# A change to a kernel

A Trainium2 kernel in raw Bass for eight cores. Each change is traced through the code before it is run; then its result is given, and at the end why.

## The inputs

From the reference program:

~~~python
D_MODEL = 1024
BATCH = 1
SEQ = 512
DEPTH = 1
CHUNK = 64
EPS = 1e-6
NEG_INF = -1e30
SSD_EXPAND = 2
D_SSD = SSD_EXPAND * D_MODEL
SSD_HEAD_DIM = 64
SSD_HEADS = D_SSD // SSD_HEAD_DIM
SSD_GROUPS = 4
SSD_STATE = 128
CONV_K = 4
CONV_DIM = D_SSD + 2 * SSD_GROUPS * SSD_STATE
ATTN_HEAD_DIM = 64
ATTN_HEADS = D_MODEL // ATTN_HEAD_DIM
ATTN_KV_HEADS = 4
ROPE_DIM = ATTN_HEAD_DIM // 4
ROPE_THETA = 500000.0
IDX_HEADS = 8
IDX_DIM = 64
DSA_MAX_TOPK = 256
QBLOCK = 128
IN_SIZES = (D_SSD, CONV_DIM, SSD_HEADS,
            ATTN_HEADS * ATTN_HEAD_DIM, ATTN_KV_HEADS * ATTN_HEAD_DIM, ATTN_KV_HEADS * ATTN_HEAD_DIM,
            IDX_HEADS * IDX_DIM, IDX_DIM, IDX_HEADS,
            D_MODEL, D_MODEL)
IN_DIM = sum(IN_SIZES)
PEER_HEADS = 8
PEER_TOPK = 16
N_KEYS = 128
N_EXPERTS = N_KEYS * N_KEYS
PEER_DKEY = 128
PEER_BLOCK = 128
kernel_name = "hybrid_ssd_dsa_peer_adaln_block"
~~~

The reference program's inputs, by name, type and shape, before any split over the cores:

~~~text
x: float32 [1, 512, 1024]
c: float32 [1, 1024]
positions: int32 [1, 512]
w_ada: float32 [1, 1024, 6144]
b_ada: float32 [1, 6144]
g_norm1: float32 [1, 1024]
g_norm2: float32 [1, 1024]
w_in: float32 [1, 1024, 9320]
conv_w: float32 [1, 4, 3072]
conv_b: float32 [1, 3072]
dt_bias: float32 [1, 32]
a_log: float32 [1, 32]
d_skip: float32 [1, 32]
g_ssd: float32 [1, 2048]
q_norm_g: float32 [1, 64]
k_norm_g: float32 [1, 64]
w_ssd_br: float32 [1, 2048, 1024]
w_attn_br: float32 [1, 1024, 1024]
w_out: float32 [1, 1024, 1024]
w_peer_q: float32 [1, 1024, 1024]
peer_subkeys: float32 [1, 8, 2, 128, 64]
peer_u: float32 [1, 16384, 1024]
peer_v: float32 [1, 16384, 1024]
~~~

## The kernel

This version passes the check below. Parts that the changes do not touch are left out, as marked.

~~~python
from contextlib import ExitStack
from itertools import islice
import numpy as np
import concourse.bass as bass
from concourse import mybir
P = 128
CORES = 8
T, D = 512, 1024
OWN = T // CORES
OWN0 = T - OWN
NT, NK = T // P, D // P
EPS = 1e-6
BIG = 1e30
SSD_H, SSD_P, SSD_G, SSD_N = 32, 64, 4, 128
D_SSD = SSD_H * SSD_P
NY = D_SSD // P
GH = SSD_H // SSD_G
NX = (D_SSD + 2 * SSD_G * SSD_N) // P
CONV_K = 4
AH, KVH, DH = 16, 4, 64
HH = AH // 2
IH = 8
TOPK = 128
ROT = 8
ROPE_THETA = 500000.0
PH, PK, NKEYS = 8, 16, 128
QH = PH // 2
C_Z, C_XS, C_B, C_C, C_DT = 0, 2048, 4096, 4608, 5120
C_Q, C_K, C_QI, C_KI, C_WI, C_G = 5152, 6176, 6688, 7200, 7264, 7272
NSMALL = SSD_H + DH + IH
CW = 512
UW = 1024
RING = 8
AC = 512
THIRD = 2 * D
SLOTS = QH * PK
TWO_PI = 2 * np.pi
# ... lines 38 to 40 left out
MAGIC = 12582912.0
PI_F = 3.1415925
OWN_PRODUCTS = ("z0", "z1", "gs", "ga")
ROW_TILES = (3, 8, 12)
ROWS_IN = (2, 2, 2, 1, 1, 3, 2, 3, 2, 3, 3, 3, 3, 0, 0, 0)
ROWS_TO = [2 + sum(ROWS_IN[:t]) for t in range(NY + 1)]
ROW_BLOCKS = (("U", 0), ("U", 1), ("V", 0), ("U", 2), ("V", 1), ("U", 3), ("V", 2), ("V", 3))
GATHERS = [(n, PK * j + i) for n, j in ROW_BLOCKS for i in range(PK)]
GATHER_AT = {g: i for i, g in enumerate(GATHERS)}
FIRST_ROUNDS = 6
ATTN0 = 6
TP_BANK = (2, 3, 4, 5, 6, 4, 5, 6, 7)
OUT_UNITS = [(n, j) for n in range(2) for j in (0, 2, 1, 3)]
def unit_names():
    u = []
    for k in range(NK // 2):
        u += [("ada0", 4 * k + i) for i in range(4)] + [("kv", k)]
    rows = iter([("row", j) for j in range(4 * NK)])
    tiles = iter([("b", j) for j in range(4)] + [(f"xs{b}", j) for b in range(SSD_G) for j in range(4)])
    u += [("qi", j) for j in range(4)] + [next(tiles)] + [("q", j) for j in range(4)] + [next(tiles)] + [("q", j) for j in range(4, 8)]
    u += [("c", 0), ("c", 1), next(tiles), ("c", 2), ("c", 3), next(tiles), next(tiles), next(rows), next(tiles), next(rows)]
    for t in range(NY):
        own = OWN_PRODUCTS[t // 4]
        u += list(islice(tiles, 1)) + [(own, 2 * (t % 4)), (own, 2 * (t % 4) + 1)] + list(islice(rows, ROWS_IN[t]))
    u += [("br_a", j) for j in range(8)] + [("br_s", j) for j in range(16)]
    u += [("out", 4 * n + j) for n, j in OUT_UNITS] + [("pq", j) for j in range(8)]
    return u
EARLY = [("br_a", 7), ("out", OUT_UNITS[0][1])]
SIDE = EARLY + [("br_s", j) for j in range(11, 16)]
ALL_UNITS = unit_names()
KV_UNITS = [u for u in ALL_UNITS if u[0] == "kv"]
UNITS = [u for u in ALL_UNITS if u not in SIDE and u not in KV_UNITS]
UNIT_AT = {n: i for i, n in enumerate(UNITS)}
VEC_ORDER = {u: i for i, u in enumerate(u for u in UNITS if u[0] == "ada0")}
ROW_ORDER = {u: i for i, u in enumerate(u for u in UNITS if u[0] == "row")}
SPLIT = {u: i for i, u in enumerate(u for u in UNITS if u[0] == "b" or u[0].startswith("xs"))}
PE_UNITS = [u for u in ALL_UNITS if u not in SPLIT and u not in VEC_ORDER and u not in ROW_ORDER and u not in KV_UNITS]
LAST = {u[0]: u for u in PE_UNITS}
PE_ORDER = {u: i for i, u in enumerate(u for u in PE_UNITS if LAST[u[0]] != u)}
PACK = (("b_ada", 2 * NK), ("g1", NK), ("mask", T), ("conv_w", NX * CONV_K), ("conv_b", NX), ("dt_bias", SSD_H), ("a_log", SSD_H),
        ("d_skip", SSD_H), ("q_g", DH), ("k_g", DH), ("mask_t", NT), ("pos", NT + 1))
PACK_AT = [(n, sum(w for _, w in PACK[:i]), w) for i, (n, w) in enumerate(PACK)]
PACK_W = sum(w for _, w in PACK)
PACK_1 = 3 * NK + T
class Steps:
    def __init__(self, eng, sem):
        self.eng, self.sem, self.n = eng, sem, 0
    def __call__(self, ins):
        ins.then_inc(self.sem, 1)
        self.n += 1
        return ins
    def wait(self, behind=0):
        if self.n > behind:
            self.eng.wait_ge(self.sem, self.n - behind)
def build(nc, A):
    F, R, U32, I32 = mybir.dt.float32, mybir.dt.float32r, mybir.dt.uint32, mybir.dt.int32
    ALU, ACT, AX = mybir.AluOpType, mybir.ActivationFunctionType, mybir.AxisListType
    BASE = 16512
    KB = 1024
    def at(name, shape, kb, dt=F):
        return nc.alloc_sbuf_tensor_at(name, shape, dt, offset=BASE + int(kb * KB))
    cpos = [64 * KB]
    def const(name, shape, dt=F):
        n = 4 * int(np.prod(shape[1:]))
        t = nc.alloc_sbuf_tensor_at(name, shape, dt, offset=BASE + cpos[0])
        cpos[0] += (n + 31) // 32 * 32
        assert cpos[0] <= 85 * KB, name
        return t
    hTh, hTl = at("hTh", [P, NK, T], 0, R), at("hTl", [P, NK, T], 16, R)
    ring = at("ring", [P, RING, UW], 32)
    ident, ones, tri, after = const("ident", [P, P]), const("ones", [P, P]), const("tri", [P, P]), const("after", [P, P])
    fold = const("fold", [P, P])
    eps = const("eps", [P, 1])
    iota16 = const("iota16", [P, PK])
    mod, cT = const("mod", [P, NK, 2]), const("cT", [P, NK])
    part, a1 = const("part", [P, 2, 2]), const("a1", [P, NK])
    pack = const("pack", [P, PACK_W])
    field = {n: pack[:, o:o + w] for n, o, w in PACK_AT}
    bada, g1 = field["b_ada"].rearrange("p (k i) -> p k i", i=2), field["g1"]
    convw, convb = field["conv_w"].rearrange("p (m k) -> p m k", k=CONV_K), field["conv_b"]
    dtb, alog, dskip, qg, kg = (field[n] for n in ("dt_bias", "a_log", "d_skip", "q_g", "k_g"))
    maskt, mask, posi = field["mask_t"], field["mask"], field["pos"].bitcast(I32)
    gssd = const("gssd", [P, D_SSD // 2])
    posf = const("posf", [P, NT + 1])
    h_last = const("h_last", [P, NK, P])
    cosT, sinT = const("cosT", [P, NT + 1, ROT]), const("sinT", [P, NT + 1, ROT])
    wS, eacs = const("wS", [P, NT, SSD_H]), const("eacs", [P, SSD_H // 2])
    wi = const("wi", [P, IH // 2])
    side0 = nc.alloc_sbuf_tensor_at("side0", [P, UW], F, offset=BASE + cpos[0])
    dt, ad, w_small = const("dt", [P, NT, SSD_H]), const("ad", [P, NT, SSD_H]), const("w_small", [P, NK, NSMALL])
    sm = const("sm", [P, 96])
    xT = at("xT", [P, NK, T], 85)
    kvw = at("kvw", [P, len(KV_UNITS), UW], 182)
    acc = at("acc", [P, 2, AC // 2], 133)
    cTz = at("cTz", [P, NK, 32], 143)
    xsq = at("xsq", [P, NK, T], 101)
    rms = at("rms", [P, T], 149)
    xdec = at("xdec", [P, NT, CW], 85)
    btok = at("btok", [P, NT, SSD_G, SSD_N], 101)
    bT = at("bT", [P, SSD_G, T], 109)
    cacc, xsl = at("cacc", [P, 2, T], 93), at("xsl", [P, 2, T], 97)
    yT = at("yT", [P, NY, OWN], 125)
    rows1 = at("rows1", [P, 2, CW], 129)
    gt1, sh2 = rows1[:, 0], rows1[:, 1]
    whi = at("whi", [P, 2, UW], 117, R)
    wlo = [at("wlo0", [P, UW], 137, R), at("wlo1", [P, UW], 145, R)]
    ada = [at("ada0", [P, UW], 133), at("ada1", [P, UW], 113)]
    st = at("st", [P, CW], 141)
    mT = at("mT", [P, SSD_H, OWN], 149)
    kk = at("kk", [P, NT, KVH + 1, DH], 157)
    qq = at("qq", [P, HH + IH // 2, DH], 162)
    vt = at("vt", [P, NT, KVH * DH], 165)
    kT = at("kT", [P, 2, T], 169)
    kiT = at("kiT", [P, T], 175)
    qT = at("qT", [P, HH // 2, P], 173)
    qiT = at("qiT", [P, 2, P], 177)
    mb = at("mb", [P, T], 180)
    y = at("y", [P, D_SSD // 2], 182)
    z = at("z", [P, D_SSD // 2], 186)
    rr = at("rr", [P, SSD_H, OWN], 182)
    gs, ga = at("gs", [P, CW], 190), at("ga", [P, CW], 192)
    attn = at("attn", [P, HH * DH], 194)
    ctok = at("ctok", [P, CW], 192)
    cacC = at("cacC", [P, SSD_G, OWN], 190)
    adz = at("adz", [P, 2 * NT - 1, SSD_H], 143)
    cC = at("cC", [P, SSD_G, OWN], 206)
    cbm = at("cbm", [P, SSD_G, OWN], 192)
    hsq = at("hsq", [P, NT * KVH + HH, DH], 196)
    rot = at("rot", [P, 4, 32, ROT], 202)
    spl = at("spl", [P, 4, P], 141)
    rl = at("rl", [P, 4, T], 149)
    sco, work = at("sco", [P, T], 196), at("work", [P, T], 198)
    selm, eqm, cum = at("selm", [P, T], 200), at("eqm", [P, T], 202), at("cum", [P, T], 204)
    pm, pexp, pts = at("pm", [P, 2, T], 196), at("pexp", [P, 2, T], 200), at("pts", [P, 2, NT, P], 109)
    ytmp, ysq = at("ytmp", [P, CW], 204), at("ysq", [P, CW], 204)
    rows2 = at("rows2", [P, 4, CW], 157)
    sc2, gt2, g2, xh = (rows2[:, i] for i in range(4))
    attnT = at("attnT", [P, 4, P], 194)
    side = [at("side1", [P, UW], 175), side0] + [at(f"side{2 + i}", [P, UW], kb) for i, kb in enumerate((109, 165, 169, 196, 200))]
    mg, mgt, mgT = at("mg", [P, CW], 173), at("mgt", [P, CW], 175), at("mgT", [P, 4, P], 178)
    x1, h2h, h2T = at("x1", [P, CW], 165), at("h2h", [P, CW], 167), at("h2T", [P, 4, P], 169)
    x1sq = at("x1sq", [P, CW], 171)
    gh, gT, sh2T = at("gh", [P, CW], 180), at("gT", [P, 4, P], 190), at("sh2T", [P, 4, P], 192)
    subk = at("subk", [P, PH, NKEYS], 149)
    pq, pqT = at("pq", [P, CW], 171), at("pqT", [P, QH, P], 173)
    sc = at("sc", [P, QH, 2, NKEYS], 182)
    h2 = at("h2", [P, D], 186)
    cand, eqa = at("cand", [P, PK, PK], 190), at("eqa", [P, PK, PK], 191)
    v8, i8 = at("v8", [P, QH, 2, PK], 193), at("i8", [P, QH, 2, PK], 193.5, U32)
    if8 = at("if8", [P, QH, 2, PK], 197.5)
    sv, ci = at("sv", [P, QH, PK], 194.25), at("ci", [P, QH, PK], 194.5, U32)
    cab, cabf = at("cab", [P, 2, 8], 194.75, U32), at("cabf", [P, 2, 8], 195)
    sel, idxf = at("sel", [P, 2, 8], 195.25), at("idxf", [P, SLOTS], 195.5)
    idx = at("idx", [P, SLOTS], 196, U32)
    gsm = at("gsm", [P, QH, 4], 196.25)
    gex, dots, gel, coef = (at(n, [P, SLOTS], 196.5 + 0.25 * i) for i, n in enumerate(("gex", "dots", "gel", "coef")))
    place = at("place", [P, 8, OWN], 198)
    outh = at("outh", [P, CW], 200)
    row_kb = [4 * i for i in range(8)] + [85 + 4 * i for i in range(11)] + [32 + 4 * i for i in range(RING)]
    rows = [at(f"row{i}", [P, D], kb) for i, kb in enumerate(row_kb)]
    NB, OVER_RING = len(row_kb), len(row_kb) - RING
    ctx = ExitStack()
    with ctx:
        bank = [ctx.enter_context(nc.psum_tensor(f"bank{i}", [P, 512], F)) for i in range(8)]
        def sem(name):
            return ctx.enter_context(nc.semaphore(name))
        unit_in = [sem(f"unit_in{i}") for i in range(RING)]
        row_in = [sem(f"row_in{i}") for i in range(NB)]
        c_in, x_in, subk_in = sem("c_in"), [sem(f"x_in{i}") for i in range(NK // 2)], sem("subk_in")
        first_in, small_in = sem("first_in"), sem("small_in")
        unit_used, ada_used = sem("unit_used"), sem("ada_used")
        act_step, dve_step, pool_step = sem("act_step"), sem("dve_step"), sem("pool_step")
        consts_made, cond_done, mod_mm, mod_out = sem("consts_made"), sem("cond_done"), sem("mod_mm"), sem("mod_out")
        ada_out, x_scaled = sem("ada_out"), sem("x_scaled")
        kv_hi, kv_lo = sem("kv_hi"), sem("kv_lo")
        late_in, row_mm, row_out, row_added = sem("late_in"), sem("row_mm"), sem("row_out"), sem("row_added")
        row_scaled, h_hi = sem("row_scaled"), sem("h_hi")
        h_lo, w_hi, w_lo = sem("h_lo"), sem("w_hi"), sem("w_lo")
        sq_done, sq_pair, ssq_done, mean_done = sem("sq_done"), sem("sq_pair"), sem("ssq_done"), sem("mean_done")
        root_done, h_ready = sem("root_done"), sem("h_ready")
        kv_done, kv_out, small_done, small_out = sem("kv_done"), sem("kv_out"), sem("small_done"), sem("small_out")
        qi_done, qi_out, q_done, q_out = sem("qi_done"), sem("qi_out"), sem("q_done"), sem("q_out")
        rope_arg, rope_done, k_ready, q_ready = sem("rope_arg"), sem("rope_done"), sem("k_ready"), sem("q_ready")
        sp_dve, sp_act, ad_done = sem("sp_dve"), sem("sp_act"), sem("ad_done")
        c_done, c_first, c_conv, c_ready = sem("c_done"), sem("c_first"), sem("c_conv"), sem("c_ready")
        tile_done, tile_first, conv_done, silu_done = sem("tile_done"), sem("tile_first"), sem("conv_done"), sem("silu_done")
        suf_done, suf_exp, seg_done, seg_exp = sem("suf_done"), sem("suf_exp"), sem("seg_done"), sem("seg_exp")
        cb_done, m_done, w_done = sem("cb_done"), sem("m_done"), sem("w_done")
        tp_done, tp_out = sem("tp_done"), sem("tp_out")
        ix_done, rl_done, ixs_done, fold_done, ixm_done = sem("ix_done"), sem("rl_done"), sem("ixs_done"), sem("fold_done"), sem("ixm_done")
        xt_done, xt_out, st_done, st_out, yo_done, y_out = sem("xt_done"), sem("xt_out"), sem("st_done"), sem("st_out"), sem("yo_done"), sem("y_out")
        own_done, own_out = sem("own_done"), sem("own_out")
        s_done, negmax, exp_done, pt_done = sem("s_done"), sem("negmax"), sem("exp_done"), sem("pt_done")
        pt_out, pv_done, attn_done = sem("pt_out"), sem("pv_done"), sem("attn_done")
        yz_done, ysq_done, yn_done = sem("yz_done"), sem("ysq_done"), sem("yn_done")
        yt_done, yt_out = sem("yt_done"), sem("yt_out")
        brs_done, bra_done, mg_done, quarters_done = sem("brs_done"), sem("bra_done"), sem("mg_done"), sem("quarters_done")
        quarters_out = sem("quarters_out")
        o_done, x1_done, x1_sq, ss2_done = sem("o_done"), sem("x1_done"), sem("x1_sq"), sem("ss2_done")
        h2_done, h2f_done, h2_out = sem("h2_done"), sem("h2f_done"), sem("h2_out")
        pq_done, pq_out, pqt_done, pqt_out = sem("pq_done"), sem("pq_out"), sem("pqt_done"), sem("pqt_out")
        sc_done, sc_out = sem("sc_done"), sem("sc_out")
        idx_ready, side_in, gexp_done, dot_done = sem("idx_ready"), sem("side_in"), sem("gexp_done"), sem("dot_done")
        gelu_done, coef_done = sem("gelu_done"), sem("coef_done")
        placed, row_used, out_made, out_done = sem("placed"), sem("row_used"), sem("out_made"), sem("out_done")
        block = ctx.enter_context(nc.Block())
        N_LATE = 3
        product_done = {"qi": (qi_done, 1), "q": (q_done, 1), "c": (c_done, 1),
                        "br_s": (brs_done, 2), "br_a": (bra_done, 1), "out": (o_done, 1)}
        for b, name in enumerate(OWN_PRODUCTS):
            product_done[name] = (own_done, b + 1)
        def unit(u):
            if u in KV_UNITS:
                return kvw[:, u[1]]
            return side[SIDE.index(u)][:] if u in SIDE else ring[:, UNIT_AT[u] % RING]
        def wait_unit(eng, u):
            if u in SIDE:
                eng.wait_ge(side_in, 16 * len(SIDE))
                return
            if u in KV_UNITS:
                eng.wait_ge(x_in[u[1]], 32)
                return
            i = UNIT_AT[u]
            eng.wait_ge(unit_in[i % RING], 16 * (i // RING + 1))
        def lo_hi(t, h):
            return t[64 * h:64 * h + 64]
        @block.sync
        def _(sp):
            sp.dma_start(cT[:], A["cT"]).then_inc(c_in, 16)
            def load(i):
                if i >= RING:
                    old = UNITS[i - RING]
                    if old in VEC_ORDER:
                        sp.wait_ge(ada_used, VEC_ORDER[old] + 1)
                    elif old in ROW_ORDER:
                        sp.wait_ge(row_added, ROW_ORDER[old] + 1)
                    elif old in SPLIT:
                        sp.wait_ge(w_lo, SPLIT[old] + 1)
                    elif old in PE_ORDER:
                        sp.wait_ge(unit_used, PE_ORDER[old] + 1)
                    else:
                        sp.wait_ge(*product_done[old[0]])
                sp.dma_start(ring[:, i % RING], A["units"][i]).then_inc(unit_in[i % RING], 16)
            x3 = A["xT"].rearrange("p (k t) -> p k t", k=NK)
            for k in range(0, NK, 2):
                sp.dma_start(xT[:, k:k + 2], x3[:, k:k + 2]).then_inc(x_in[k // 2], 16)
            for i in range(2):
                load(i)
            sp.dma_start(pack[:, 0:PACK_1], A["pack"][:, 0:PACK_1]).then_inc(first_in, 16)
            def load_kv(j):
                sp.wait_ge(x_in[j], 16)
                sp.dma_start(kvw[:, j], A["kv"][j]).then_inc(x_in[j], 16)
            load_kv(0)
            early = UNIT_AT["ada0", 2 * NK - 1] + 1
            for i in range(2, early):
                load(i)
                if i % 4 == 3 and i > 4:
                    load_kv(i // 4)
                if i == 7:
                    sp.wait_ge(c_in, 16)
                    sp.dma_start(pack[:, PACK_1:], A["pack"][:, PACK_1:]).then_inc(c_in, 16)
            sp.dma_start(w_small[:], A["w_small"].rearrange("p (k c) -> p k c", k=NK)).then_inc(small_in, 16)
            for i in range(early, len(UNITS)):
                if UNITS[i] == ("z0", 0):
                    sp.wait_ge(tp_out, 5)
                    sp.dma_start(gssd[:], A["g_ssd"]).then_inc(late_in, 16)
                    sp.dma_start(rows1[:], A["rows1"].rearrange("p (r c) -> p r c", r=2)).then_inc(late_in, 16)
                    sp.dma_start(rows2[:], A["rows2"].rearrange("p (r c) -> p r c", r=4)).then_inc(late_in, 16)
                if UNITS[i] == ("xs2", 0):
                    sp.wait_ge(tp_out, 9)
                    sp.wait_ge(ix_done, 4)
                    sp.wait_ge(cb_done, 1)
                    sp.wait_ge(w_done, 1)
                    for n in range(len(EARLY)):
                        sp.dma_start(side[n][:], A["side"][n]).then_inc(side_in, 16)
                if UNITS[i] == ("br_a", 2):
                    sp.wait_ge(pv_done, HH)
                    for n in range(len(EARLY), len(SIDE)):
                        sp.dma_start(side[n][:], A["side"][n]).then_inc(side_in, 16)
                if UNITS[i] == ("pq", 0):
                    sp.wait_ge(y_out, SSD_G)
                    sp.dma_start(subk[:], A["subkeys"].rearrange("p (h n) -> p h n", n=NKEYS)).then_inc(subk_in, 16)
# ... lines 323 to 345 left out
            def low_part(u):
                m = SPLIT[u]
                pool.wait_ge(w_hi, m + 1)
                pool.tensor_tensor(wlo[m % 2][:], unit(u), whi[:, m % 2].bitcast(F), ALU.subtract).then_inc(w_lo, 1)
# ... lines 350 to 385 left out
        def _(act):
# ... lines 387 to 397 left out
            def high_part(u):
                m = SPLIT[u]
                wait_unit(act, u)
                if m >= 2:
                    act.wait_ge(tile_done, m - 1)
                elif m:
                    act.wait_ge(kv_done, NK // 2 - 1 + NT)
                else:
                    act.wait_ge(kv_done, NK // 2 - 1)
                act.activation(whi[:, m % 2], unit(u), ACT.Copy).then_inc(w_hi, 1)
            tile_unit = list(SPLIT)
            def kv_high(j):
                wait_unit(act, ("kv", j))
                if j >= 2:
                    act.wait_ge(kv_done, j - 1)
                act.activation(whi[:, j % 2], unit(("kv", j)), ACT.Copy).then_inc(kv_hi, 1)
            def high(k):
                act.wait_ge(h_ready, k + 1)
                act.activation(hTh[:, k], xT[:, k], ACT.Copy).then_inc(h_hi, 1)
# ... lines 417 to 458 left out
            def first_tap(n):
                m = NY + n if n < 4 else n - 4
                act.wait_ge(tile_done, n + 1)
                if n >= 2:
                    act.wait_ge(silu_done, n - 1)
                act.activation(cacc[:, n % 2], bank[n % 2][:], ACT.Identity, scale=convw[:, m, 3:4],
                               bias=convb[:, m:m + 1]).then_inc(tile_first, 1)
                if 0 < n < len(tile_unit) - 2:
                    high_part(tile_unit[n + 2])
            def silu(n):
                act.wait_ge(conv_done, n + 1)
                if n >= 6:
                    act.wait_ge(xt_done, n - 5)
                act.activation(bT[:, n] if n < 4 else xsl[:, n % 2], cacc[:, n % 2], ACT.Silu).then_inc(silu_done, 1)
            tp_dst = [kT[:, 0], kT[:, 1], kiT[:], qT[:].rearrange("p j c -> p (j c)"), qiT[:].rearrange("p j c -> p (j c)")]
            tp_dst += [btok[:, k].rearrange("p g n -> p (g n)") for k in range(NT)]
            def tp_evac(n):
                act.wait_ge(tp_done, n + 1)
                w = 256 if n == 4 else 512
                act.activation(tp_dst[n], bank[TP_BANK[n]][:, 0:w], ACT.Copy).then_inc(tp_out, 1)
# ... lines 479 to 512 left out
            def scaled_row(j):
                if j % NK:
                    wait_unit(act, ("row", j))
                    act.activation(unit(("row", j)), unit(("row", j)), ACT.Copy, scale=cT[:, j % NK:j % NK + 1]).then_inc(row_scaled, 1)
# ... lines 517 to 522 left out
            def state_copy(g):
                act.wait_ge(st_done, g + 1)
                if g:
                    act.wait_ge(yo_done, g)
                act.activation(st[:], bank[5][:], ACT.Copy).then_inc(st_out, 1)
            def y_square(g):
                p0 = slice(64 * (g // 2), 64 * (g // 2) + 64)
                act.wait_ge(yz_done, g + 1)
                if g:
                    act.wait_ge(ysq_done, g)
                act.activation(ysq[p0], y[p0, CW * (g % 2):CW * (g % 2) + CW], ACT.Square,
                               accum_out=sm[p0, 64 + g:65 + g]).then_inc(ysq_done, 1)
            def y_sqrt(g):
                p0 = slice(64 * (g // 2), 64 * (g // 2) + 64)
                act.wait_ge(ysq_done, g + 1)
                act.activation(sm[p0, 72 + g:73 + g], sm[p0, 64 + g:65 + g], ACT.Sqrt, scale=1.0 / CW, bias=eps[p0]).then_inc(root_done, 1)
            def y_transposed(g):
                act.wait_ge(yt_done, g + 1)
                act.activation(yT[:, 4 * g:4 * g + 4].rearrange("p j t -> p (j t)"), bank[6][:, 0:256], ACT.Copy).then_inc(yt_out, 1)
            def own_product(i):
                dst = (z[:, 0:CW], z[:, CW:], gs[:], ga[:])[i]
                act.wait_ge(own_done, i + 1)
                act.activation(dst, bank[3][:], ACT.Silu if i < 2 else ACT.Sigmoid).then_inc(own_out, 1)
            for t in range(NY):
# ... lines 547 to 553 left out
                if a == HH + 1:
                    act.wait_ge(quarters_done, 1)
                    act.activation(attnT[:].rearrange("p j c -> p (j c)"), bank[4][:], ACT.Copy).then_inc(quarters_out, 1)
                if t and t % 4 == 0:
# ... lines 558 to 583 left out
            for i in range(2):
                act.wait_ge(quarters_done, 2 + i)
                act.activation(mgT[:, 2 * i:2 * i + 2].rearrange("p j c -> p (j c)"), bank[(5, 3)[i]][:, 256 * i:256 * i + 256],
                               ACT.Copy).then_inc(quarters_out, 1)
            act.wait_ge(quarters_done, 4)
            act.activation(sh2T[:].rearrange("p j c -> p (j c)"), bank[1][:], ACT.Copy).then_inc(quarters_out, 1)
            for i in range(2):
                act.wait_ge(x1_done, i + 1)
                act.activation(x1sq[:, 256 * i:256 * i + 256], x1[:, 256 * i:256 * i + 256], ACT.Square,
                               accum_out=sm[:, 80 + i:81 + i]).then_inc(x1_sq, 1)
                act.wait_ge(quarters_done, 5 + i)
                act.activation(gT[:, 2 * i:2 * i + 2].rearrange("p j c -> p (j c)"), bank[(5, 7)[i]][:, 256 * i:256 * i + 256],
                               ACT.Copy).then_inc(quarters_out, 1)
            act.wait_ge(ss2_done, 1)
            act.activation(sm[:, 82:83], bank[3][:, 0:1], ACT.Sqrt, scale=1.0 / D, bias=eps[:]).then_inc(root_done, 1)
            for j in range(QH):
                if j:
                    act.wait_ge(pq_done, j + 1)
                    act.activation(pq[:, j * P:(j + 1) * P], bank[j][:, 0:P], ACT.Copy).then_inc(pq_out, 1)
                act.wait_ge(pqt_done, j + 1)
                act.activation(pqT[:, j], bank[4 + j % 2][:, 0:P], ACT.Copy).then_inc(pqt_out, 1)
                if j == 0:
                    for i in range(2):
                        act.wait_ge(quarters_done, 7 + i)
                        act.activation(h2T[:, 2 * i:2 * i + 2].rearrange("p j c -> p (j c)"), bank[(1, 3)[i]][:, 256 * i:256 * i + 256],
                                       ACT.Copy).then_inc(quarters_out, 1)
# ... lines 610 to 618 left out
            def best_exp(j):
                act.wait_ge(idx_ready, 2 * j + 3)
                act.activation(gex[:, PK * j:PK * j + PK], sv[:, j], ACT.Exp, bias=gsm[:, j, 0:1],
                               accum_out=gsm[:, j, 1:2]).then_inc(gexp_done, 1)
            def gelu(j):
                act.wait_ge(dot_done, PK * j + PK)
                act.activation(gel[:, PK * j:PK * j + PK], dots[:, PK * j:PK * j + PK], ACT.Gelu).then_inc(gelu_done, 1)
            def places(j):
                act.wait_ge(coef_done, j + 1)
                for s in range(PK * j, PK * j + PK):
                    if s >= 8:
                        act.wait_ge(row_used, s - 7)
                    act.activation(place[:, s % 8], fold[:, 0:OWN], ACT.Copy, scale=coef[:, s:s + 1]).then_inc(placed, 1)
# ... lines 632 to 639 left out
        def _(dve):
            step = Steps(dve, dve_step)
            def do(ins):
                step(ins)
                step.wait()
            def normalise(k):
                step(dve.tensor_tensor(xT[:, k], xT[:, k], bank[7][:], ALU.mult))
            def kv_low(j):
                dve.wait_ge(kv_hi, j + 1)
                dve.tensor_tensor(wlo[j % 2][:], unit(("kv", j)), whi[:, j % 2].bitcast(F), ALU.subtract).then_inc(kv_lo, 1)
            def shifted(k):
                dve.scalar_tensor_tensor(xT[:, k], mask[:], mod[:, k, 0:1], xT[:, k], ALU.mult, ALU.add).then_inc(h_ready, 1)
            def low(k):
                dve.wait_ge(h_hi, k + 1)
                dve.tensor_tensor(hTl[:, k], xT[:, k], hTh[:, k].bitcast(F), ALU.subtract).then_inc(h_lo, 1)
# ... lines 655 to 722 left out
            NKH = NT * KVH
# ... lines 724 to 782 left out
            def conv(n):
                m = NY + n if n < 4 else n - 4
                dve.wait_ge(tile_first, n + 1)
                for k in range(1, CONV_K):
                    ins = dve.scalar_tensor_tensor(cacc[:, n % 2, k:], bank[n % 2][:, 0:T - k], convw[:, m, 3 - k:4 - k],
                                                   cacc[:, n % 2, k:], ALU.mult, ALU.add)
                    if k < CONV_K - 1:
                        do(ins)
                    else:
                        ins.then_inc(conv_done, 1)
            def index_scores():
                for n in range(4):
                    dve.wait_ge(rl_done, n + 1)
                    if n == 0:
                        ins = dve.tensor_scalar(sco[:], rl[:, 0], wi[:, 0:1], None, ALU.mult)
                    else:
                        ins = dve.scalar_tensor_tensor(sco[:], rl[:, n], wi[:, n:n + 1], sco[:], ALU.mult, ALU.add)
                    do(ins)
                dve.sem_inc(ixs_done, 1)
            def index_mask():
                dve.wait_ge(fold_done, 1)
                do(dve.tensor_tensor(sco[:], bank[6][:], mask[:], ALU.mult))
                dve.sem_inc(ixm_done, 1)
            def index_floor():
                do(dve.tensor_scalar(work[:], mask[:], -1.0, BIG, ALU.add, ALU.mult))
                do(dve.tensor_tensor(sco[:], sco[:], work[:], ALU.add))
# ... lines 809 to 825 left out
            def threshold():
                for h in range(2):
                    step(dve.tensor_copy(lo_hi(other, h), lo_hi(best, 1 - h)[:, ::-1]))
                step.wait()
                do(dve.tensor_tensor(other[:, 1:], best[:, 0:TOPK - 1], other[:, 1:], ALU.min))
                do(dve.tensor_reduce(sm[:, 7:8], work[:, T // 2 + TOPK - 1:], AX.X, ALU.max))
            def select():
                do(dve.tensor_scalar(selm[:], sco[:], sm[:, 7:8], 0.0, ALU.is_gt, ALU.add, accum_out=sm[:, 8:9]))
                do(dve.tensor_scalar(eqm[:], sco[:], sm[:, 7:8], None, ALU.is_equal))
                do(dve.tensor_tensor_scan(cum[:], eqm[:], eqm[:], 0.0, ALU.add, ALU.max))
                do(dve.tensor_scalar(sm[:, 9:10], sm[:, 8:9], -1.0, float(TOPK), ALU.mult, ALU.add))
            def select_rest():
                do(dve.scalar_tensor_tensor(cum[:], cum[:], sm[:, 9:10], eqm[:], ALU.is_le, ALU.mult))
                do(dve.tensor_tensor(selm[:], selm[:], cum[:], ALU.add))
                do(dve.tensor_scalar(mb[:], selm[:], -1.0, BIG, ALU.add, ALU.mult))
                do(dve.tensor_scalar(eqm[:], mask[:], -1.0, BIG, ALU.add, ALU.mult))
                do(dve.tensor_tensor(mb[:], mb[:], eqm[:], ALU.min))
            def mod_row(row, b, n):
                dve.wait_ge(row_mm, n)
                dve.tensor_tensor(row[:], bank[b][:], row[:], ALU.add).then_inc(row_out, 1)
            conv(0)
            dve.wait_ge(q_out, 1)
            head_norm([(qq[:, 0:HH], NKH)], NKH, HH, qg)
            dve.wait_ge(qi_out, 2)
            rope([(qq[:], NT, (KVH + 1) * NT)])
            dve.sem_inc(q_ready, 1)
            conv(1)
            for f in range(SSD_G):
                m = NX - SSD_G + f
                dve.wait_ge(c_first, 1 + SSD_G)
                for k in range(1, CONV_K):
                    ins = dve.scalar_tensor_tensor(cacC[:, f], bank[7][:, f * P + 64 - k:f * P + P - k],
                                                   convw[:, m, 3 - k:4 - k], cacC[:, f], ALU.mult, ALU.add)
                    if k < CONV_K - 1:
                        do(ins)
                    else:
                        ins.then_inc(c_conv, 1)
            index_scores()
            conv(2)
            index_mask()
            conv(3)
            index_floor()
            top_rounds(0, FIRST_ROUNDS)
            dve.wait_ge(suf_exp, 4)
            step(dve.tensor_tensor(wS[:, 0:3], wS[:, 0:3], dt[:, 0:3], ALU.mult))
            step(dve.tensor_tensor(wS[0:64, 3], wS[0:64, 3], dt[0:64, 3], ALU.mult))
            step(dve.tensor_copy(wS[64:128, 3], dt[64:128, 3]))
            step.wait()
            dve.sem_inc(w_done, 1)
            def own_pairs():
                dve.wait_ge(cb_done, 1)
                do(dve.tensor_tensor(cbm[64:128], bank[2][64:128, P:P + SSD_G * OWN].rearrange("p (g l) -> p g l", g=SSD_G),
                                     tri[64:128, 64:128].unsqueeze(1).to_broadcast([64, SSD_G, OWN]), ALU.mult))
                for g in range(SSD_G):
                    dve.wait_ge(seg_exp, g + 1)
                    m8 = mT[64:128, GH * g:GH * g + GH]
                    dve.tensor_tensor(m8, m8, cbm[64:128, g].unsqueeze(1).to_broadcast([64, GH, OWN]), ALU.mult).then_inc(m_done, 1)
            def state_in(n):
                g, f = n // 4, n % 4
                h0 = GH * g + 2 * f
                dve.wait_ge(xt_done, n + 1)
                if g:
                    dve.wait_ge(yo_done, g)
                if n == 0:
                    dve.wait_ge(w_done, 1)
                x4 = bank[2][:].rearrange("p (t h d) -> p t h d", t=NT, h=2)
                for t in range(NT):
                    step(dve.tensor_tensor(xdec[:, t, f * P:f * P + P].rearrange("p (h d) -> p h d", h=2), x4[:, t],
                                           wS[:, t, h0:h0 + 2].unsqueeze(2).to_broadcast([P, 2, SSD_P]), ALU.mult))
                p0, c, _ = group(g)
                step(dve.tensor_tensor(y[p0, c.start + f * P:c.start + f * P + P].rearrange("p (h d) -> p h d", h=2), x4[64:128, 3],
                                       dskip[64:128, h0:h0 + 2].unsqueeze(2).to_broadcast([64, 2, SSD_P]), ALU.mult))
                step.wait()
                dve.sem_inc(xt_out, 1)
            def group(g):
                p0 = slice(64 * (g // 2), 64 * (g // 2) + 64)
                return p0, slice(CW * (g % 2), CW * (g % 2) + CW), [sm[p0, c + g:c + g + 1] for c in (64, 68, 72, 76)]
            def y_in(g):
                p0, c, _ = group(g)
                q = g % 2
                dve.wait_ge(yo_done, g + 1)
                do(dve.tensor_tensor(ytmp[p0].rearrange("p (h d) -> p h d", d=SSD_P), bank[5][p0].rearrange("p (h d) -> p h d", d=SSD_P),
                                     eacs[p0, GH * q:GH * q + GH].unsqueeze(2).to_broadcast([64, GH, SSD_P]), ALU.mult))
                do(dve.tensor_tensor(ytmp[p0], bank[6][p0], ytmp[p0], ALU.add))
                do(dve.tensor_tensor(y[p0, c], y[p0, c], ytmp[p0], ALU.add))
                dve.sem_inc(y_out, 1)
                dve.wait_ge(own_out, q + 1)
                dve.tensor_tensor(y[p0, c], y[p0, c], z[p0, c], ALU.mult).then_inc(yz_done, 1)
            def y_norm(g):
                p0, c, (ss, ms, rt, rs) = group(g)
                dve.wait_ge(root_done, g + 4)
                do(dve.reciprocal(rs, rt))
                dve.wait_ge(late_in, 16 * N_LATE)
                dve.scalar_tensor_tensor(y[p0, c], y[p0, c], rs, gssd[p0, c], ALU.mult, ALU.mult).then_inc(yn_done, 1)
            def attention_out():
                dve.wait_ge(exp_done, HH)
                do(dve.reciprocal(sm[:, 32:40], sm[:, 24:32]))
                dve.wait_ge(pv_done, HH)
                dve.tensor_tensor(attn[:].rearrange("p (e j d) -> p e j d", e=2, j=4), bank[7][:].rearrange("p (e j d) -> p e j d", e=2, j=4),
                                  sm[:, 32:40].rearrange("p (j e) -> p e j", e=2).unsqueeze(3).to_broadcast([P, 2, 4, DH]),
                                  ALU.mult).then_inc(attn_done, 1)
            for t in range(NY):
                a = t - ATTN0
                if 0 <= a < HH:
                    dve.wait_ge(s_done, a + 1)
                    if a >= 2:
                        dve.wait_ge(exp_done, a - 1)
                    do(dve.tensor_tensor_reduce(out=pm[:, a % 2], in0=bank[4][:], in1=mb[:], scale=DH ** -0.5, scalar=-3e38,
                                                op0=ALU.add, op1=ALU.max, accum_out=sm[:, 8 + a:9 + a]))
                    dve.tensor_scalar(sm[:, 16 + a:17 + a], sm[:, 8 + a:9 + a], -1.0, None, ALU.mult).then_inc(negmax, 1)
                if a == HH:
                    attention_out()
                if t >= 6 and t % 4 == 2:
                    y_in((t - 6) // 4)
                if t >= 7 and t % 4 == 3:
                    y_norm((t - 7) // 4)
                if t == 0:
                    own_pairs()
                if t - 1 in ROW_TILES:
                    dve.wait_ge(late_in, 16 * N_LATE)
                    n = ROW_TILES.index(t - 1)
                    mod_row((gt1, sh2, sc2)[n], 6, n + 1)
                conv(4 + t)
                if t:
                    state_in(t - 1)
                if t < 3:
                    top_rounds(*(FIRST_ROUNDS + (TOPK // 8 - FIRST_ROUNDS) * n // 3 for n in (t, t + 1)))
                if t == 3:
                    threshold()
                    select()
                if t == 4:
                    select_rest()
            state_in(15)
            y_in(3)
            y_norm(3)
            dve.wait_ge(own_out, 4)
            dve.wait_ge(bra_done, 1)
            do(dve.tensor_tensor(mgt[:], bank[0][:], ga[:], ALU.mult))
            for i, c in enumerate((slice(0, 256), slice(256, CW))):
                dve.wait_ge(brs_done, i + 1)
                do(dve.tensor_tensor(mg[:, c], bank[1 + i][:, 0:256], gs[:, c], ALU.mult))
                dve.tensor_tensor(mg[:, c], mg[:, c], mgt[:, c], ALU.add).then_inc(mg_done, 1)
            mod_row(gt2, 7, 4)
            dve.wait_ge(row_out, 3)
            do(dve.scalar_tensor_tensor(sc2[:], sc2[:], 1.0, g2[:], ALU.add, ALU.mult))
            for i in range(2):
                c = slice(256 * i, 256 * i + 256)
                dve.wait_ge(*((o_done, 1) if i else (unit_used, PE_ORDER["out", 3] + 1)))
                do(dve.tensor_tensor(x1[:, c], bank[(6, 4)[i]][:, 0:256], gt1[:, c], ALU.mult))
                do(dve.tensor_tensor(x1[:, c], x1[:, c], xh[:, c], ALU.add))
                dve.sem_inc(x1_done, 1)
                do(dve.tensor_tensor(gh[:, c], x1[:, c], sc2[:, c], ALU.mult))
                dve.sem_inc(h2_done, 1)
            dve.wait_ge(root_done, 8)
            do(dve.reciprocal(sm[:, 83:84], sm[:, 82:83]))
            for c in (slice(0, 256), slice(256, CW)):
                dve.scalar_tensor_tensor(h2h[:, c], gh[:, c], sm[:, 83:84], sh2[:, c], ALU.mult, ALU.add).then_inc(h2_done, 1)
            dve.wait_ge(pq_done, 1)
            do(dve.tensor_copy(pq[:, 0:P], bank[2][:, 0:P]))
            dve.scalar_tensor_tensor(pq[:, 0:P], bank[0][:, 0:P], sm[:, 83:84], pq[:, 0:P], ALU.mult, ALU.add).then_inc(pq_out, 1)
            def best_of(j, b):
                src = [bank[6 + e][:, 0:NKEYS] for e in range(2)] if j == b == 0 else [sc[:, j, e] for e in range(2)]
                for e in range(2):
                    step(dve.max(v8[:, j, e, 8 * b:8 * b + 8], src[e]))
                step.wait()
                for e in range(2):
                    step(dve.max_index(i8[:, j, e, 8 * b:8 * b + 8], v8[:, j, e, 8 * b:8 * b + 8], src[e]))
                step.wait()
                step(dve.tensor_copy(if8[:, j, :, 8 * b:8 * b + 8], i8[:, j, :, 8 * b:8 * b + 8]))
            def sums(j, n):
                c = cand[:].rearrange("p a b -> p (a b)")[:, 0:n * n]
                do(dve.tensor_tensor(c.rearrange("p (a b) -> p a b", a=n), v8[:, j, 0, 0:n].unsqueeze(2).to_broadcast([P, n, n]),
                                     v8[:, j, 1, 0:n].unsqueeze(1).to_broadcast([P, n, n]), ALU.add))
                return c
            def pick(j, b, row, n, bits):
                o = slice(8 * b, 8 * b + 8)
                do(dve.max(sv[:, j, o], row))
                do(dve.max_index(ci[:, j, o], sv[:, j, o], row))
                step(dve.tensor_scalar(cab[:, 0], ci[:, j, o], bits, None, ALU.logical_shift_right))
                do(dve.tensor_scalar(cab[:, 1], ci[:, j, o], n - 1, None, ALU.bitwise_and))
                do(dve.tensor_copy(cabf[:], cab[:]))
                q = eqa[:].rearrange("p a b -> p (a b)")[:, 0:PK * n]
                q3 = q.rearrange("p (a b) -> p a b", a=PK)
                q4 = q.rearrange("p (e k j) -> p e k j", e=2, k=8)
                do(dve.tensor_tensor(q3, cabf[:].rearrange("p e k -> p (e k)").unsqueeze(2).to_broadcast([P, PK, n]),
                                     iota16[:, 0:n].unsqueeze(1).to_broadcast([P, PK, n]), ALU.is_equal))
                do(dve.tensor_tensor(q4, q4, if8[:, j, :, 0:n].unsqueeze(2).to_broadcast([P, 2, 8, n]), ALU.mult))
                do(dve.tensor_reduce(sel[:].rearrange("p e k -> p (e k)"), q3, AX.X, ALU.add))
                c = slice(PK * j + 8 * b, PK * j + 8 * b + 8)
                do(dve.scalar_tensor_tensor(idxf[:, c], sel[:, 0], float(NKEYS), sel[:, 1], ALU.mult, ALU.add))
                if j == b == 0:
                    c = slice(1, 8)
                dve.tensor_copy(idx[:, c], idxf[:, c]).then_inc(idx_ready, 1)
            def choose_first(j):
                if j:
                    dve.wait_ge(sc_out, 2 * j + 2)
                else:
                    dve.wait_ge(sc_done, 1)
                best_of(j, 0)
                if j == 0:
                    step.wait()
                    dve.sem_inc(h2_done, 1)
                    do(dve.scalar_tensor_tensor(idxf[:, 0:1], if8[:, 0, 0, 0:1], float(NKEYS), if8[:, 0, 1, 0:1], ALU.mult, ALU.add))
                    dve.tensor_copy(idx[:, 0:1], idxf[:, 0:1]).then_inc(idx_ready, 1)
                pick(j, 0, sums(j, 8), 8, 3)
            def choose_rest(j):
                if j == 0:
                    dve.wait_ge(sc_out, 2)
                for e in range(2):
                    step(dve.match_replace(sc[:, j, e], v8[:, j, e, 0:8], sc[:, j, e], -3e38))
                step(dve.tensor_scalar(gsm[:, j, 0:1], sv[:, j, 0:1], -1.0, None, ALU.mult))
                step.wait()
                best_of(j, 1)
                row = sums(j, PK)
                do(dve.match_replace(row, sv[:, j, 0:8], row, -3e38))
                pick(j, 1, row, PK, 4)
            def choose(j):
                choose_first(j)
                choose_rest(j)
            def products(j):
                if j == 0:
                    dve.wait_ge(h2_out, 2)
                for s in range(PK * j, PK * j + PK):
                    n = GATHER_AT["U", s]
                    dve.wait_ge(row_in[n % NB], 16 * (n // NB + 1))
                    r = rows[n % NB][:]
                    dve.tensor_tensor_reduce(out=r, in0=r, in1=h2[:], scale=1.0, scalar=0.0, op0=ALU.mult, op1=ALU.add,
                                             accum_out=dots[:, s:s + 1]).then_inc(dot_done, 1)
            def weights(j):
                c = slice(PK * j, PK * j + PK)
                dve.wait_ge(gexp_done, j + 1)
                do(dve.reciprocal(gsm[:, j, 2:3], gsm[:, j, 1:2]))
                dve.wait_ge(gelu_done, j + 1)
                dve.scalar_tensor_tensor(coef[:, c], gel[:, c], gsm[:, j, 2:3], gex[:, c], ALU.mult, ALU.mult).then_inc(coef_done, 1)
            choose(0)
            choose(1)
            products(0)
            choose(2)
            weights(0)
            products(1)
            choose(3)
            weights(1)
            products(2)
            weights(2)
            products(3)
            weights(3)
            dve.wait_ge(row_used, SLOTS)
            do(dve.tensor_tensor(outh[:], bank[2][:], gt2[:], ALU.mult))
            dve.tensor_tensor(outh[:], outh[:], x1[:], ALU.add).then_inc(out_made, 1)
        @block.tensor
        def _(pe):
            pe.wait_ge(consts_made, 1)
            pe.wait_ge(sq_pair, 1)
            for t in range(NT):
                ins = pe.matmul(bank[7][:, t:t + 1], xsq[:, 0, t * P:(t + 1) * P], ones[:, 0:1], start=True, stop=True)
            ins.then_inc(ssq_done, 1)
            def mod_row(r, b):
                pe.wait_ge(row_added, NK * (r + 1))
                for h in range(2):
                    ins = pe.matmul(lo_hi(bank[b], h), ones[:, 0:64], ada[r % 2][:, CW * h:CW * h + CW], start=True, stop=True)
                ins.then_inc(row_mm, 1)
            def free(name, j, ins):
                ins.then_inc(product_done[name][0] if LAST[name] == (name, j) else unit_used, 1)
            def pair(name, j, units, lhs, b, width=CW):
                wait_unit(pe, (name, j))
                n = UW // (2 * width)
                w = unit((name, j)).rearrange("p (k h c) -> p k h c", k=n, h=2)
                for a in range(n):
                    k = n * (j % units) + a
                    for h in range(2):
                        ins = pe.matmul(lo_hi(b, h)[:, 0:width], lhs(k), w[:, a, h], start=(k == 0), stop=(k == n * units - 1))
                free(name, j, ins)
            own = lambda k: h_last[:, k, P - OWN:]
            def ada_unit(n, i):
                wait_unit(pe, ("ada0", 4 * n + i))
                w = unit(("ada0", 4 * n + i)).rearrange("p (f k c) -> p f k c", f=2, k=2)
                for f in range(2):
                    for k in range(2):
                        r = 64 * f + 32 * k
                        ins = pe.matmul(bank[5 + n % 2][r:r + 32, 0:AC // 2], cTz[:, 2 * i + f], w[:, f, k], start=(i == 0), stop=(i == 3))
                ins.then_inc(ada_used, 1)
            def ada_first(k):
                for i in range(2):
                    wait_unit(pe, ("ada0", 2 * k + i))
                    w = unit(("ada0", 2 * k + i)).rearrange("p (f c) -> p f c", f=4)
                    for f in range(4):
                        ins = pe.matmul(bank[5 - k][32 * f:32 * f + 32, 0:AC // 2], cTz[:, 4 * i + f], w[:, f], start=(i == 0), stop=(i == 1))
                    ins.then_inc(ada_used, 1)
            def ada_group(n):
                if n >= 2:
                    pe.wait_ge(mod_out, n)
                for i in range(4):
                    ada_unit(n, i)
            def columns(b, s):
                for i in range(2):
                    ins = pe.transpose(b[:, AC // 2 + i * P:AC // 2 + i * P + P], acc[:, s, i * P:i * P + P], ident[:])
                ins.then_inc(mod_mm, 1)
            def mod_cols(n):
                pe.wait_ge(ada_out, n + 2)
                columns(bank[5 + n % 2], n % 2)
# ... lines 1126 to 1258 left out
            def x_t(n):
                pe.wait_ge(silu_done, 4 + n + 1)
                if n:
                    pe.wait_ge(xt_out, n)
                else:
                    pe.wait_ge(m_done, 1)
                for t in range(NT):
                    ins = pe.transpose(bank[2][:, t * P:(t + 1) * P], xsl[:, n % 2, t * P:(t + 1) * P], ident[:])
                ins.then_inc(xt_done, 1)
            def state(g):
                pe.wait_ge(xt_out, 4 * g + 4)
                if g:
                    pe.wait_ge(y_out, g)
                else:
                    pe.wait_ge(tp_out, 9)
                for t in range(NT):
                    n = 64 if t == 3 else P
                    ins = pe.matmul(bank[5][:], btok[0:n, t, g], xdec[0:n, t], start=(t == 0), stop=(t == NT - 1))
                ins.then_inc(st_done, 1)
# ... lines 1278 to 1289 left out
            def y_t(g):
                p0 = slice(64 * (g // 2), 64 * (g // 2) + 64)
                pe.wait_ge(yn_done, g + 1)
                for f in range(4):
                    c = CW * (g % 2) + P * f
                    ins = pe.transpose(bank[6][:, OWN * f:OWN * f + OWN], y[p0, c:c + P], ident[p0, p0])
                ins.then_inc(yt_done, 1)
            def scores(n):
                if n:
                    pe.wait_ge(pt_out, n)
                else:
                    pe.wait_ge(tp_out, 9)
                e = slice(64 * (n % 2), 64 * (n % 2) + 64)
                for h in range(2):
                    ins = pe.matmul(lo_hi(bank[4], h), qT[e, n // 2, 64 * h:64 * h + 64], kT[e, h], start=True, stop=True)
                ins.then_inc(s_done, 1)
            def weights_t(n):
                pe.wait_ge(exp_done, n + 1)
                for t in range(NT):
                    ins = pe.transpose(bank[4][:, t * P:(t + 1) * P], pexp[:, n % 2, t * P:(t + 1) * P], ident[:])
                ins.then_inc(pt_done, 1)
            def values(n):
                pe.wait_ge(pt_out, n + 1)
                e, j = n % 2, n // 2
                for h in range(2):
                    o = lo_hi(bank[7], h)[:, (4 * e + j) * DH:(4 * e + j + 1) * DH]
                    kv = 2 * h + e
                    for t in range(NT):
                        ins = pe.matmul(o, pts[:, n % 2, t, 64 * h:64 * h + 64], vt[:, t, kv * DH:(kv + 1) * DH],
                                        start=(t == 0), stop=(t == NT - 1))
                ins.then_inc(pv_done, 1)
            def quarters(o, src, js=range(4)):
                for j in js:
                    ins = pe.transpose(o[:, j * P:(j + 1) * P], src[:, j * P:(j + 1) * P], ident[:])
                ins.then_inc(quarters_done, 1)
            def by_quarter(x):
                return lambda k: x[:, k % 4, 64 * (k // 4):64 * (k // 4) + 64]
# ... lines 1327 to 1376 left out
            def br_s(j, parts):
                wait_unit(pe, ("br_s", j))
                w = unit(("br_s", j)).rearrange("p (h c) -> p h c", h=2)
                for i in parts:
                    for h in range(2):
                        ins = pe.matmul(lo_hi(bank[1 + i], h)[:, 0:256], yT[:, j], w[:, h, 256 * i:256 * i + 256], start=(j == 0), stop=(j == 15))
                if 1 in parts:
                    free("br_s", j, ins)
                return ins
# ... lines 1386 to 1407 left out
            def query(j, i, src, o):
                wait_unit(pe, ("pq", 2 * j + i))
                w = unit(("pq", 2 * j + i)).rearrange("p (k h c) -> p k h c", k=4, h=2)
                for a in range(4):
                    k = 4 * (a // 2) + 2 * i + a % 2
                    for h in range(2):
                        ins = pe.matmul(lo_hi(o, h)[:, 0:P], by_quarter(src)(k), w[:, a, h], start=(k == 0), stop=(k == NK - 1))
                return ins
# ... lines 1416 to 1422 left out
            def head_query(j, i):
                pe.wait_ge(quarters_out, 7 + i)
                ins = query(j, i, h2T, bank[j])
                if i:
                    ins.then_inc(pq_done, 1)
            def query_t(j):
                pe.wait_ge(pq_out, j + 1)
                pe.transpose(bank[4 + j % 2][:, 0:P], pq[:, j * P:(j + 1) * P], ident[:]).then_inc(pqt_done, 1)
            def key_scores(j):
                pe.wait_ge(pqt_out, j + 1)
# ... lines 1433 to 1480 left out
def lay_out(inp):
# ... lines 1482 to 1484 left out
    def block(w):
        return [w[256 * j:256 * j + 256].reshape(2, P, CW).transpose(1, 0, 2).reshape(P, UW) for j in range(NK // 2)]
    def tiles(w):
        return [w[:, P * j:P * j + P].reshape(NK, P, P).transpose(1, 0, 2).reshape(P, UW) for j in range(4)]
    def pair(lo, hi):
        width = lo.shape[1]
        n = UW // (2 * width)
        w = np.stack([lo, hi], axis=1)
        return [w[n * P * j:n * P * (j + 1)].reshape(n, P, 2, width).transpose(1, 0, 2, 3).reshape(P, UW)
                for j in range(w.shape[0] // (n * P))]
    def halves(w):
        n = w.shape[1] // 2
        return pair(w[:, :n], w[:, n:])
# ... lines 1498 to 1503 left out
    heads = a["w_peer_q"][0].reshape(2, 2, 2, P, 2, QH, P).transpose(5, 1, 3, 0, 2, 4, 6)
    parts["pq"] = [heads[j, i].reshape(P, UW) for j in range(QH) for i in range(2)]
    for b in range(SSD_G):
        parts[f"xs{b}"] = tiles(cols(C_XS + CW * b))
# ... lines 1508 to 1537 left out
        at = np.zeros(T, pos.dtype)
# ... lines 1539 to 1548 left out
def kernel(**inputs):
# ... lines 1550 to 1553 left out
    aps = {n: nc.dram_tensor(n, v.shape, mybir.dt.from_np(v.dtype), kind="ExternalInput").ap() for n, v in maps[0].items()}
    aps["out"] = nc.dram_tensor("out", (P, CW), mybir.dt.float32, kind="ExternalOutput").ap()
# ... lines 1556 to 1560 left out
~~~

## The check

Each version is built for the chip and then run in the instruction-level simulator with its race detector on. The run must end, and the outputs must be finite and agree with the reference within bounds. A version can fail by a data race, a semaphore race, a deadlock, NaN or inf, wrong values, a read of memory that it has not written, or a refusal by the build. The simulator fills memory that was never written with NaN and refuses most reads of bytes that still belong to an earlier tile.

## Change 1, to the kernel above

~~~diff
--- before.py
+++ after.py
@@ -179,7 +179,7 @@
     side = [at("side1", [P, UW], 175), side0] + [at(f"side{2 + i}", [P, UW], kb) for i, kb in enumerate((109, 165, 169, 196, 200))]
     mg, mgt, mgT = at("mg", [P, CW], 173), at("mgt", [P, CW], 175), at("mgT", [P, 4, P], 178)
     x1, h2h, h2T = at("x1", [P, CW], 165), at("h2h", [P, CW], 167), at("h2T", [P, 4, P], 169)
-    x1sq = at("x1sq", [P, CW], 171)
+    x1sq, shw = at("x1sq", [P, CW], 171), at("shw", [P, P], 143)
     gh, gT, sh2T = at("gh", [P, CW], 180), at("gT", [P, 4, P], 190), at("sh2T", [P, 4, P], 192)
     subk = at("subk", [P, PH, NKEYS], 149)
     pq, pqT = at("pq", [P, CW], 171), at("pqT", [P, QH, P], 173)
@@ -976,13 +976,14 @@
                 dve.sem_inc(x1_done, 1)
                 do(dve.tensor_tensor(gh[:, c], x1[:, c], sc2[:, c], ALU.mult))
                 dve.sem_inc(h2_done, 1)
+            dve.wait_ge(quarters_done, 6)
+            do(dve.tensor_copy(shw[:], bank[2][:, 0:P]))
             dve.wait_ge(root_done, 8)
             do(dve.reciprocal(sm[:, 83:84], sm[:, 82:83]))
             for c in (slice(0, 256), slice(256, CW)):
                 dve.scalar_tensor_tensor(h2h[:, c], gh[:, c], sm[:, 83:84], sh2[:, c], ALU.mult, ALU.add).then_inc(h2_done, 1)
             dve.wait_ge(pq_done, 1)
-            do(dve.tensor_copy(pq[:, 0:P], bank[2][:, 0:P]))
-            dve.scalar_tensor_tensor(pq[:, 0:P], bank[0][:, 0:P], sm[:, 83:84], pq[:, 0:P], ALU.mult, ALU.add).then_inc(pq_out, 1)
+            dve.scalar_tensor_tensor(pq[:, 0:P], bank[0][:, 0:P], sm[:, 83:84], shw[:], ALU.mult, ALU.add).then_inc(pq_out, 1)
             def best_of(j, b):
                 src = [bank[6 + e][:, 0:NKEYS] for e in range(2)] if j == b == 0 else [sc[:, j, e] for e in range(2)]
                 for e in range(2):
~~~

### Trace

1. Hunks in order.
 - `shw` is allocated, [P, P] float32 at 143 KB.
 - DVE gains `wait_ge(quarters_done, 6)` and a copy of `bank[2][:, 0:P]` into `shw`, ahead of `wait_ge(root_done, 8)`.
 - After `pq_done` 1, the old copy into `pq[:, 0:P]` goes, and the final op takes `shw[:]` as in1.

2. Bytes of `shw`: 128 × 4 = 512 bytes, so 143 to 143.5 KB. `spl` and `st` span 141 to 143 and end at its start; `wlo1` begins at 145. `cTz` (8 × 32 × 4 = 1024 bytes) and `adz` (7 × 32 × 4 = 896 bytes) do overlap. The row buffers cover 0–32, 85–129 and 32–64 KB; the side buffers start at 109, 165, 169, 175, 196 and 200 KB, plus `side0` in the constants. None reaches 143.

3. Can a use of `cTz` or `adz` still be live? `cTz` is read in `ada_unit` and `ada_first` by TensorE, long before. `adz` has its uses in left-out lines. Its name and size tie it to the suffix sums, and DVE passed `wait_ge(suf_exp, 4)` before w_done. A TensorE read of either, issued before quarters_done 6, has also completed: the Trainium skill's TensorE page says matmuls start and complete in program order. No printed later use exists.

4. Is `shw` written before it is read? `do(...)` increments `dve_step` and waits for it, so the copy has landed before the later `scalar_tensor_tensor`. One writer, one reader, both [P, 128].

5. Are the operands legal? The copy reads PSUM and writes SBUF. The final op has in0 in bank 0, in1 in SBUF and a [P, 1] scalar from `sm`; one PSUM tensor input, as the skill's PSUM page requires. All start at partition 0.

6. Can the new wait be met? ACT's counts fix the numbering of quarters_done: 1 `attnT`, 2–3 `mgT`, 4 `sh2T`, 5–6 `gT`, 7–8 `h2T`. Numbers 5 and 6 transpose `gh`, whose halves are announced by h2_done 1 and 2. DVE makes both increments in the loop just before the wait. The destinations are banks 5 and 7; bank 7's gt2 row was taken by `mod_row(gt2, 7, 4)` earlier. ACT's x1_done 1 and 2 also precede the wait. Quarters 7 and 8 need h2_done 3 and 4, which come after it, but the threshold is 6. No cycle appears in the printed lines.

7. Does quarters_done 6 imply that bank 2 holds the finished shift product? `query(0, i, sh2T, bank[2])` is presumably the writer, but its call and the TensorE main sequence are in left-out lines (1416–1422, 1433–1480). If both of its halves are issued before the second `gh` transpose, in-order completion covers them. If one is issued later, the copy races. This cannot be closed from print.

8. What do printed lines say about that place? `sh2T` is evacuated at quarters_done 4, before any x1 half is awaited. Its weights are pq 0 and 1. Eight units before pq 0 in `UNITS` is br_s 10, as seven out units remain there; pq 1 replaces the first ring-held out unit. Both are freed before the out product ends, so the weights can be present while DVE forms `x1` and `gh`. The shift query is thus able to run before the `gh` transposes, and nothing printed places it later.

9. Can a later write of bank 2 overtake the copy? `head_query(2, i)` writes `bank[2]` and waits for quarters_out 7 and 8. These follow h2_done 3 and 4, both incremented after the copy's `step.wait()`. The last earlier reader of bank 2, the second `mg` product, is before it on DVE and awaited. The move therefore orders copy against `head_query(2)` directly.

10. The removed copy: was anything waiting on it? It fed only the final op; `pq_out` 1 still comes from that op. `pq` shares 171 KB with `x1sq`. The first write to `pq` still follows pq_done 1 and root_done 8, so ACT's squares and their reduction are finished. `dve_step` is counted by `Steps`, so its thresholds follow the move.

11. Weighing: space, operands, visibility and wait progress close. The riskiest access is the early read of `bank[2][:, 0:P]`, relying on `dve.wait_ge(quarters_done, 6)` and TensorE's in-order completion; its remaining doubt is the unseen place of the shift query, and the fault there would be a data race. The printed evidence favours an early query, so a pass is forecast.

Verdict before the run: it passes the check (chance of passing: 74 in 100).

### Result

The version passed the check. It also gave the right result on a Trainium2 chip.

## Why change 1 passed

A near version failed with a data race:

~~~text
RaceCondition: Single-core race (core 0)
WRITE(pq_149) without proper synchronization with prior op WRITE(x1sq_144) which is Activation instruction #211, but this WRITE is only synchronized with Activation instructions through #210.
Prior Instruction I-1665 : ACT Activation wait:S[x1_done]>=1 out=[dt.float32@x1sq_144_set:[[512, 128], [1, 256]], dt.float32@sm_76_set+80:[[96, 128], [1, 1]]] in=[dt.float32@x1_141_set:[[512, 128], [1, 256]], 0, 1, 0] func=ActivationFunctionType.Square  update:S[x1_sq]++1
Current Instruction I-2685 : DVE TensorCopy wait:S[quarters_done]>=6 out=[dt.float32@pq_149_set:[[512, 128], [1, 128]]] in=[dt.float32@bank2_set:[[512, 128], [1, 128]]]  update:S[dve_step]++1
~~~

From that version to this one:

~~~diff
--- before.py
+++ after.py
@@ -180,5 +180,5 @@
     mg, mgt, mgT = at("mg", [P, CW], 173), at("mgt", [P, CW], 175), at("mgT", [P, 4, P], 178)
     x1, h2h, h2T = at("x1", [P, CW], 165), at("h2h", [P, CW], 167), at("h2T", [P, 4, P], 169)
-    x1sq = at("x1sq", [P, CW], 171)
+    x1sq, shw = at("x1sq", [P, CW], 171), at("shw", [P, P], 143)
     gh, gT, sh2T = at("gh", [P, CW], 180), at("gT", [P, 4, P], 190), at("sh2T", [P, 4, P], 192)
     subk = at("subk", [P, PH, NKEYS], 149)
@@ -978,5 +978,5 @@
                 dve.sem_inc(h2_done, 1)
             dve.wait_ge(quarters_done, 6)
-            do(dve.tensor_copy(pq[:, 0:P], bank[2][:, 0:P]))
+            do(dve.tensor_copy(shw[:], bank[2][:, 0:P]))
             dve.wait_ge(root_done, 8)
             do(dve.reciprocal(sm[:, 83:84], sm[:, 82:83]))
@@ -984,5 +984,5 @@
                 dve.scalar_tensor_tensor(h2h[:, c], gh[:, c], sm[:, 83:84], sh2[:, c], ALU.mult, ALU.add).then_inc(h2_done, 1)
             dve.wait_ge(pq_done, 1)
-            dve.scalar_tensor_tensor(pq[:, 0:P], bank[0][:, 0:P], sm[:, 83:84], pq[:, 0:P], ALU.mult, ALU.add).then_inc(pq_out, 1)
+            dve.scalar_tensor_tensor(pq[:, 0:P], bank[0][:, 0:P], sm[:, 83:84], shw[:], ALU.mult, ALU.add).then_inc(pq_out, 1)
             def best_of(j, b):
                 src = [bank[6 + e][:, 0:NKEYS] for e in range(2)] if j == b == 0 else [sc[:, j, e] for e in range(2)]
~~~

The early write was the easiest place to break. `pq` and `x1sq` both start at 171, and ACT's `Square` ops write `x1sq` after `x1_done`. The near version copied `bank[2][:, 0:P]` into `pq[:, 0:P]` right after `dve.wait_ge(quarters_done, 6)`. Its message names that pair: DVE I-2685 writing `pq_149` against ACT I-1665 writing `x1sq_144`, with DVE synchronised with Activation only through #210 while the square is #211. `quarters_done` is raised by TensorE for transposes of `gh`, which DVE announces through `h2_done`; by the message, that count orders nothing after the square.

This version sends the copy to `shw` at 143, 512 bytes that end at 143.5. `st` and `spl` end at 143 and `wlo1` starts at 145; `cTz` and `adz` are earlier uses. The first write of `pq` is now the final op, behind `dve.wait_ge(root_done, 8)`. That count comes from ACT's `Sqrt`, which stands after both squares in ACT's strict FIFO queue and waits for `ss2_done`. The copy itself is complete through `do`, and in1 of the final op is in SBUF beside one PSUM input.

That the shift product is finished in bank 2 at `quarters_done` 6 rests on TensorE calls that are left out; the race-checked pass supports it. The rule, two writes to shared bytes need an order, is the message's.

The trace in hindsight. The forecast was right. Step 10 decided it: "The first write to `pq` still follows pq_done 1 and root_done 8, so ACT's squares and their reduction are finished." That is the hazard of the near version, though the step treats it briefly and step 11 ranks bank 2 first. Steps 7 and 8 rested on left-out lines: the place of the shift query was inferred from ring reuse, where the recount holds (seven ring-held `out` units, so `br_s` 10 is eight before `pq` 0). Step 3 guessed the uses of `adz` from its name and size, and step 9 took the `h2_done` waits of the last transposes as given. The pass settles the bank 2 order and the reuse of 143 for the simulator's detector; the separate chip run gave the right result.

To carry over. When a copy is moved ahead of a wait, check every buffer that shares the destination's bytes, and whether the remaining wait orders the engine that last wrote them, as `quarters_done` did not for ACT's write of `x1sq`.
